# Rebalancing of the MLP step across engines, with weight splitting carried over from one block to the next, and a new PSUM placement for three-bank score tiles

A Trainium2 kernel in raw Bass, reviewed for correctness before it was run.

## The reference

~~~python
import math
import jax, jax.numpy as jnp
from jax import lax
import numpy as np
D_MODEL = 1024
BATCH = 1
SEQ = 2048
DEPTH = 1
CHUNK = 64
Q_BLOCK = 128
N_MIXERS = 3
D_FF = 4 * D_MODEL
EPS = 1e-6
A_HEADS = 8
A_HEAD_DIM = D_MODEL // (2 * A_HEADS)
A_V_DIM = 2 * A_HEAD_DIM
POOL_WINDOWS = (2, 4, 8, 16)
POOL_GROUP = D_MODEL // len(POOL_WINDOWS)
C_HEADS = 8
C_HEAD_DIM = D_MODEL // C_HEADS
C_KV_HEADS = 2
IDX_HEADS = 8
IDX_DIM = 64
TOPK_MAX = 256
C_SPLIT_SIZES = (C_HEADS * C_HEAD_DIM, C_KV_HEADS * C_HEAD_DIM, C_KV_HEADS * C_HEAD_DIM,
                 IDX_HEADS * IDX_DIM, IDX_DIM, IDX_HEADS)
C_IN = sum(C_SPLIT_SIZES)
kernel_name = "hybrid_diffattn_pool_dsa_trunk"
def _n_layers_of(mixer):
    return len([i for i in range(DEPTH) if i % N_MIXERS == mixer])
def rms_norm(x, g):
    xf = x.astype(jnp.float32)
    y = xf * lax.rsqrt(jnp.mean(xf * xf, axis=-1, keepdims=True) + EPS)
    return (y * g.astype(jnp.float32)).astype(x.dtype)
def diff_attention(h, w_in, q_g, k_g, lq1, lk1, lq2, lk2, sub_g, w_out, lambda_init):
    B, S, _ = h.shape
    H, Dh = A_HEADS, A_HEAD_DIM
    q, k, v = jnp.split(h @ w_in, 3, axis=-1)
    q = rms_norm(q.reshape(B, S, H, 2, Dh), q_g)
    k = rms_norm(k.reshape(B, S, H, 2, Dh), k_g)
    v = v.reshape(B, S, H, A_V_DIM)
    f32 = jnp.float32
    lam = (jnp.exp(jnp.sum(lq1.astype(f32) * lk1.astype(f32)))
           - jnp.exp(jnp.sum(lq2.astype(f32) * lk2.astype(f32))) + lambda_init)
    nb = S // Q_BLOCK
    qb = q.reshape(B, nb, Q_BLOCK, H, 2, Dh).transpose(1, 0, 2, 3, 4, 5)
    key_chunk = jnp.arange(S) // CHUNK
    scale = Dh ** -0.5
    def block(args):
        qi, bi = args
        q_chunk = (bi * Q_BLOCK + jnp.arange(Q_BLOCK)) // CHUNK
        mask = key_chunk[None, :] <= q_chunk[:, None]
        s = jnp.einsum('bqhmd,bshmd->bhmqs', qi, k).astype(f32) * scale
        s = jnp.where(mask, s, -jnp.inf)
        p = jax.nn.softmax(s, axis=-1)
        pd = (p[:, :, 0] - lam * p[:, :, 1]).astype(v.dtype)
        return jnp.einsum('bhqs,bshe->bqhe', pd, v)
    o = lax.map(block, (qb, jnp.arange(nb)))
    o = o.transpose(1, 0, 2, 3, 4).reshape(B, S, H, A_V_DIM)
    o = rms_norm(o, sub_g) * (1.0 - lambda_init)
    return o.reshape(B, S, H * A_V_DIM) @ w_out
def pool_mixer(h, w_group, scale):
    B, S, D = h.shape
    hf = h.astype(jnp.float32)
    cs = jnp.pad(jnp.cumsum(hf, axis=1), ((0, 0), (1, 0), (0, 0)))
    t = jnp.arange(S)
    outs = []
    for g, w in enumerate(POOL_WINDOWS):
        c = cs[:, :, g * POOL_GROUP:(g + 1) * POOL_GROUP]
        prev = jnp.pad(c, ((0, 0), (w - 1, 0), (0, 0)))[:, :S]
        count = jnp.minimum(t + 1, w).astype(jnp.float32)
        mean = (c[:, 1:] - prev) / count[None, :, None]
        outs.append(mean - hf[:, :, g * POOL_GROUP:(g + 1) * POOL_GROUP])
    pooled = jnp.stack(outs, axis=2).astype(h.dtype)
    y = jnp.einsum('bsgc,gce->bsge', pooled, w_group).reshape(B, S, D)
    return y * scale
def dsa_attention(h, w_in, q_g, k_g, w_out):
    B, S, _ = h.shape
    H, G, Dh = C_HEADS, C_KV_HEADS, C_HEAD_DIM
    R = H // G
    f32 = jnp.float32
    offsets = list(np.cumsum(C_SPLIT_SIZES)[:-1])
    q, k, v, iq, ik, iw = jnp.split(h @ w_in, offsets, axis=-1)
    q = rms_norm(q.reshape(B, S, G, R, Dh), q_g)
    k = rms_norm(k.reshape(B, S, G, Dh), k_g)
    v = v.reshape(B, S, G, Dh)
    iq = iq.reshape(B, S, IDX_HEADS, IDX_DIM)
    iw = iw * (IDX_HEADS ** -0.5)
    topk = min(TOPK_MAX, S // 4)
    nb = S // Q_BLOCK
    qb = q.reshape(B, nb, Q_BLOCK, G, R, Dh).transpose(1, 0, 2, 3, 4, 5)
    iqb = iq.reshape(B, nb, Q_BLOCK, IDX_HEADS, IDX_DIM).transpose(1, 0, 2, 3, 4)
    iwb = iw.reshape(B, nb, Q_BLOCK, IDX_HEADS).transpose(1, 0, 2, 3)
    key_chunk = jnp.arange(S) // CHUNK
    def block(args):
        qi, iqi, iwi, bi = args
        q_chunk = (bi * Q_BLOCK + jnp.arange(Q_BLOCK)) // CHUNK
        admissible = key_chunk[None, :] <= q_chunk[:, None]
        logits = jnp.einsum('bqhd,bsd->bqhs', iqi, ik).astype(f32) * (IDX_DIM ** -0.5)
        score = jnp.einsum('bqh,bqhs->bqs', iwi.astype(f32), jax.nn.relu(logits))
        score = jnp.where(admissible[None], score, -jnp.inf)
        _, idx = lax.top_k(score, topk)
        valid = (idx // CHUNK) <= q_chunk[None, :, None]
        k_sel = jax.vmap(lambda kk, ii: kk[ii])(k, idx)
        v_sel = jax.vmap(lambda vv, ii: vv[ii])(v, idx)
        s = jnp.einsum('bqgrd,bqjgd->bqgrj', qi, k_sel).astype(f32) * (Dh ** -0.5)
        s = jnp.where(valid[:, :, None, None, :], s, -jnp.inf)
        p = jax.nn.softmax(s, axis=-1).astype(v.dtype)
        return jnp.einsum('bqgrj,bqjgd->bqgrd', p, v_sel)
    o = lax.map(block, (qb, iqb, iwb, jnp.arange(nb)))
    o = o.transpose(1, 0, 2, 3, 4, 5).reshape(B, S, H * Dh)
    return o @ w_out
def setup_inputs(seed: int = 0) -> dict:
    key = jax.random.key(seed)
    ks = jax.random.split(key, 24)
    f32 = jnp.float32
    nA, nB, nC = _n_layers_of(0), _n_layers_of(1), _n_layers_of(2)
    def w(k, shape, fan_in, gain=1.0):
        return jax.random.normal(k, shape, f32) * (gain * fan_in ** -0.5)
    def g(k, shape):
        return 1.0 + 0.02 * jax.random.normal(k, shape, f32)
    def lam(k, shape):
        return 0.1 * jax.random.normal(k, shape, f32)
    return {
        "x": jax.random.normal(ks[0], (BATCH, SEQ, D_MODEL), f32),
        "norm1_g": g(ks[1], (DEPTH, D_MODEL)),
        "norm2_g": g(ks[2], (DEPTH, D_MODEL)),
        "a_w_in": w(ks[3], (nA, D_MODEL, 3 * D_MODEL), D_MODEL),
        "a_q_norm_g": g(ks[4], (nA, A_HEAD_DIM)),
        "a_k_norm_g": g(ks[5], (nA, A_HEAD_DIM)),
        "a_lambda_q1": lam(ks[6], (nA, A_HEAD_DIM)),
        "a_lambda_k1": lam(ks[7], (nA, A_HEAD_DIM)),
        "a_lambda_q2": lam(ks[8], (nA, A_HEAD_DIM)),
        "a_lambda_k2": lam(ks[9], (nA, A_HEAD_DIM)),
        "a_subln_g": g(ks[10], (nA, A_V_DIM)),
        "a_w_out": w(ks[11], (nA, A_HEADS * A_V_DIM, D_MODEL), A_HEADS * A_V_DIM, 0.5),
        "b_w_group": w(ks[12], (nB, len(POOL_WINDOWS), POOL_GROUP, POOL_GROUP), POOL_GROUP),
        "b_scale": g(ks[13], (nB, D_MODEL)),
        "c_w_in": w(ks[14], (nC, D_MODEL, C_IN), D_MODEL),
        "c_q_norm_g": g(ks[15], (nC, C_HEAD_DIM)),
        "c_k_norm_g": g(ks[16], (nC, C_HEAD_DIM)),
        "c_w_out": w(ks[17], (nC, C_HEADS * C_HEAD_DIM, D_MODEL), C_HEADS * C_HEAD_DIM, 0.5),
        "mlp_w1": w(ks[18], (DEPTH, D_MODEL, D_FF), D_MODEL),
        "mlp_w2": w(ks[19], (DEPTH, D_FF, D_MODEL), D_FF, 0.5),
    }
def reference(x, norm1_g, norm2_g, a_w_in, a_q_norm_g, a_k_norm_g, a_lambda_q1, a_lambda_k1,
              a_lambda_q2, a_lambda_k2, a_subln_g, a_w_out, b_w_group, b_scale, c_w_in,
              c_q_norm_g, c_k_norm_g, c_w_out, mlp_w1, mlp_w2):
    h = x
    for i in range(DEPTH):
        m, j = i % N_MIXERS, i // N_MIXERS
        u = rms_norm(h, norm1_g[i])
        if m == 0:
            lambda_init = 0.8 - 0.6 * math.exp(-0.3 * i)
            y = diff_attention(u, a_w_in[j], a_q_norm_g[j], a_k_norm_g[j], a_lambda_q1[j],
                               a_lambda_k1[j], a_lambda_q2[j], a_lambda_k2[j], a_subln_g[j],
                               a_w_out[j], lambda_init)
        elif m == 1:
            y = pool_mixer(u, b_w_group[j], b_scale[j])
        else:
            y = dsa_attention(u, c_w_in[j], c_q_norm_g[j], c_k_norm_g[j], c_w_out[j])
        h = h + y
        u = rms_norm(h, norm2_g[i])
        h = h + jnp.square(jax.nn.relu(u @ mlp_w1[i])) @ mlp_w2[i]
    return h
_drawn_inputs = setup_inputs
def setup_inputs(seed=0):
    import zlib
    import numpy as np
    out = dict(_drawn_inputs(seed))
    spreads = {}
    factors = {'norm1_g': 3.651,
     'norm2_g': 4.854,
     'a_q_norm_g': 7.743,
     'a_k_norm_g': 6.673,
     'a_lambda_q1': 5.427,
     'a_lambda_k2': 8.0,
     'a_subln_g': 6.43}
    for name, (base, spread) in spreads.items():
        noise = np.random.default_rng([zlib.crc32(name.encode()), seed]).standard_normal(out[name].shape)
        drawn = base * np.exp(spread * noise) if base else spread * noise
        out[name] = __import__('jax').numpy.asarray(drawn.astype(out[name].dtype))
    for name, factor in factors.items():
        out[name] = (out[name] * factor).astype(out[name].dtype)
    return out
~~~

## The kernel before

This version passed the check below.

Parts that the change does not touch are left out, as marked.

~~~python
from contextlib import ExitStack
import concourse.bass as bass
from concourse import mybir
F32 = mybir.dt.float32
F32R = mybir.dt.float32r
BF16 = mybir.dt.bfloat16
ACT = mybir.ActivationFunctionType
ALU = mybir.AluOpType
AX = mybir.AxisListType
P = 128
S, D, DFF = 2048, 1024, 4096
H, DH = 8, 64
HD = 2 * DH
NT = S // P
KT = D // P
HALF = KT // 2
BANK = 512
TPB = BANK // P
EPS = 1e-6
SCALE = DH ** -0.5
LAMBDA_INIT = 0.2
MASKED = -1e30
US = 4
BIG = 8
def banks_of(t):
    return t // TPB + 1
def bank_width(t, bank):
    return min(BANK, (t + 1) * P - bank * BANK)
def pieces_of(t, m):
    nb = banks_of(t)
    if nb == 1:
        return [(0, 1, 2 * m + t % 2)]
    if nb == 2:
        return [(0, 2, 2 * m)]
    if nb == 3:
        return [(2, 1, 3), (0, 2, 0)] if m else [(0, 2, 0), (2, 1, 2)]
    return [(0, 2, 0), (2, 2, 2)]
def piece_keys(t, first, banks):
    return slice(first * BANK, min((first + banks) * BANK, (t + 1) * P))
def count_of(t):
    return len(pieces_of(t, 0))
GROUPS = sum(banks_of(t) for t in range(NT))
PIECES = sum(count_of(t) for t in range(NT))
WIDE = sum(count_of(t) for t in range(NT) if count_of(t) > 1)
def split(a):
    return a // NT, a % NT
def group_count(a, n):
    h, t = split(a)
    return h * GROUPS + sum(banks_of(i) for i in range(t)) + n + 1
def groups_through(a):
    return group_count(a, banks_of(a % NT) - 1)
# ... lines 52 to 62 left out
def last_users():
    users, held = {}, {}
    for a in range(H * NT):
        for m in range(2):
            for k, (first, banks, place) in enumerate(pieces_of(a % NT, m)):
                users[a, m, k] = [held[b] for b in range(place, place + banks) if b in held]
                for b in range(place, place + banks):
                    held[b] = (a, m, k)
    return users
LAST_USERS = last_users()
def turn_order():
    order = [("qk", n) for n in range(NT)]
    for a in range(H * NT):
        h, j = split(a)
        qk = [("qk", a + NT - 1)] if a and a + NT - 1 < H * NT else []
        p = [("p", a - 1, n) for n in range(banks_of((a - 1) % NT))] if a else []
        order += qk + p if j >= BIG else p + qk
    order += [("p", H * NT - 1, n) for n in range(banks_of(NT - 1))]
    return order
TURNS = {what: i for i, what in enumerate(turn_order())}
TURN_LIST = list(TURNS)
CT = 8
CHUNKS = NT // CT
FT = 4
def attention_steps(nc, x, norm1_g, w_in, q_g, k_g, lambdas, w_out, o_dram, u_dram, u_ring, kv0,
                    w_out_raw, w_out_hi, w_out_lo):
    with ExitStack() as ctx:
        def sb(name, shape, dt=F32):
            return ctx.enter_context(nc.sbuf_tensor(name, shape, dt))
        def ps(name, shape):
            return ctx.enter_context(nc.psum_tensor(name, shape, F32))
        def sem(name):
            return ctx.enter_context(nc.semaphore(name))
# ... lines 96 to 156 left out
        u_stored = [sem(f"u_stored{n}") for n in range(US)]
        u_loaded = [sem(f"u_loaded{n}") for n in range(US)]
        w_loaded = [sem(f"w_loaded{n}") for n in range(4)]
        w_hi_set, w_lo_set = sem("w_hi_set"), [sem(f"w_lo_set{n}") for n in range(4)]
# ... lines 161 to 178 left out
        ALL = H * NT
# ... lines 180 to 191 left out
        def act_split_weights(act, hp, pieces):
            for n in pieces:
                if hp:
                    act.wait_ge(proj_half, 2 * hp * NT - (1 if n < 2 else 0))
                act.wait_ge(w_loaded[n], (hp + 1) * 48)
                act.activation(w_piece(w_hi, n), raw_piece(n), ACT.Copy).then_inc(w_hi_set, 1)
        def low_weights(engine, hp, n):
            engine.wait_ge(w_hi_set, hp * 4 + n + 1)
            engine.tensor_tensor(w_piece(w_lo, n), raw_piece(n), w_piece(w_hi, n).bitcast(F32), ALU.subtract)\
                .then_inc(w_lo_set[n], 1)
        def pe_project(pe, n, half, quarters=(0, 1)):
            hp, j = split(n)
            if quarters[0] == 0:
# ... lines 205 to 209 left out
                if hp == 0:
                    pe.wait_ge(u_lo_set, n + 1)
                else:
                    pe.wait_ge(u_loaded[n % US], 16 * ((n - NT) // US + 1))
            u = u_ring[:, n % US]
            for q in quarters:
# ... lines 216 to 253 left out
        def act_v(act, n):
# ... lines 255 to 258 left out
            act.activation(v_s[hp % 2][:, j, 0:HD], qkv[:, n % 2, 2 * HD:3 * HD], ACT.Copy).then_inc(v_hi_set, 1)
        def low_v(engine, n):
            hp, j = split(n)
            v = v_s[hp % 2]
            engine.wait_ge(v_hi_set, n + 1)
            engine.tensor_tensor(v[:, j, HD:2 * HD], qkv[:, n % 2, 2 * HD:3 * HD],
                                 v[:, j, 0:HD].bitcast(F32), ALU.subtract).then_inc(v_lo_set, 1)
        def slot_of(*what):
            return TURNS[what] % 2
# ... lines 268 to 276 left out
        def pe_turn_qk(pe, n):
# ... lines 278 to 283 left out
            last.then_inc(qk_turned, 1)
        def turned(slot, g, rows=slice(0, P)):
            return turn[rows, slot, g * 2 * P:(g + 1) * 2 * P].rearrange("p (m r) -> p m r", m=2)
        def act_turned_qk(act, n):
# ... lines 288 to 394 left out
        def dve_turned_p(dve, a, n):
            g, width = group_count(a, n), bank_width(a % NT, n)
            dve.wait_ge(pt_hi_set, g)
            dve.tensor_tensor(pt_lo[:, g % 2, 0:width], turn[:, slot_of("p", a, n), 0:width],
                              pt_hi[:, g % 2, 0:width].bitcast(F32), ALU.subtract).then_inc(pt_lo_set, 1)
        def pe_values(pe, a, n):
            h, t = split(a)
# ... lines 402 to 445 left out
        def store_output(sp, a):
            h, t = split(a)
            sp.wait_ge(o_normed, a + 1)
            sp.dma_start(o_dram[t * P:(t + 1) * P, h * HD:(h + 1) * HD], o_sum[:, a % 2, :])\
              .then_inc(o_stored[a % 2], 16)
        def load_u(sp, n):
            sp.wait_ge(proj_half, 2 * (n - US) + 2)
            if n - NT < US:
                sp.wait_ge(u_stored[n % US], 16 * (NT // US))
            sp.dma_start(u_ring[:, n % US].rearrange("p a k r -> p (a k r)").bitcast(F32), u_dram[n % NT])\
              .then_inc(u_loaded[n % US], 16)
        with nc.Block() as block:
            @block.sync
# ... lines 459 to 505 left out
            def _(pool):
# ... lines 507 to 531 left out
                def split_w_out(kt):
                    pool.wait_ge(w_out_hi_set, kt + 1)
                    pool.tensor_tensor(w_out_lo[:, kt, :], w_out_raw[:, kt, :],
                                       w_out_hi[:, kt, :].bitcast(F32), ALU.subtract).then_inc(w_out_lo_set, 1)
                def small_step(a, n):
                    j = a % NT
# ... lines 538 to 691 left out
            def _(dve):
# ... lines 693 to 698 left out
                def low_u(j):
                    dve.wait_ge(u_hi_set, j + 1)
                    dve.tensor_tensor(u_ring[:, j % US, 1].rearrange("p k r -> p (k r)"),
                                      flat[:, (j % 2) * D:(j % 2 + 1) * D],
                                      u_ring[:, j % US, 0].rearrange("p k r -> p (k r)").bitcast(F32),
                                      ALU.subtract).then_inc(u_lo_set, 1)
                dve.memset(qk_sq[:, :, DH:DH + 1], EPS).then_inc(eps_set, 1)
                dve.wait_ge(g1_loaded, 16)
# ... lines 707 to 721 left out
                dve.wait_ge(lam_step, 2)
                dve.tensor_tensor(lam_d[:, :], lam_e[:, 1:2], lam_e[:, 0:1], ALU.subtract).then_inc(lam_step, 1)
                dve.wait_ge(lam_step, 3)
                dve.tensor_scalar(neg_lam[:, :], lam_d[:, :], LAMBDA_INIT, None, ALU.subtract)\
# ... lines 726 to 896 left out
def output_step(nc, x, o_dram, sub_g, norm2_g, h_dram, u2_dram, w_hi, w_lo, u4,
                w1, w1_raw, w1_loaded):
    with ExitStack() as ctx:
        def sb(name, shape, dt=F32):
            return ctx.enter_context(nc.sbuf_tensor(name, shape, dt))
        def sem(name):
            return ctx.enter_context(nc.semaphore(name))
# ... lines 904 to 920 left out
        o_turn = ctx.enter_context(nc.psum_tensor("o_turn", [P, D], F32))
        u_turn = ctx.enter_context(nc.psum_tensor("u_turn", [P, D], F32))
        product = ctx.enter_context(nc.psum_tensor("product", [P, 2, D], F32))
# ... lines 924 to 934 left out
        LAST = NT // 2 - 1
        def rounds(engine, tile):
            for r in range(CT // 2 + 1):
                for q in range(2):
# ... lines 939 to 942 left out
            for q in range(2):
                tile(LAST, q)
        def static(r, value):
            return isinstance(r, int) and r == value
        def kept(r, q):
# ... lines 948 to 954 left out
        with nc.Block() as block:
            @block.sync
            def _(sp):
# ... lines 958 to 965 left out
                def store_u(r, q):
# ... lines 967 to 970 left out
                    sp.wait_ge(u_lo_set, r * 2 + q + 1)
                    sp.dma_start(u2_dram[0, at, :], u_hi[:, q, :].bitcast(F32)).then_inc(u_stored[q], 16)
                    sp.dma_start(u2_dram[1, at, :], u_lo[:, q, :].bitcast(F32)).then_inc(u_stored[q], 16)
                def tile(r, q):
                    ats = {"this": rows(r, q), "next": rows(r + 1, q)}
# ... lines 976 to 979 left out
                    if not static(r, LAST):
                        load(r + 1, q, ats["next"])
                with nc.allow_non_contiguous_dma("a gain, once"):
                    sp.dma_start(g_raw[:, :], sub_g.rearrange("a d -> d a")).then_inc(gain_loaded, 16)
                load(0, 0, rows(0, 0))
# ... lines 985 to 990 left out
                for q in range(2):
                    sp.wait_ge(h_stored[q], 16 * NT // 2)
                    sp.wait_ge(u_stored[q], 32 * ((NT - CT) // 2 + 1))
            @block.gpsimd
            def _(pool):
                pool.memset(ident[:, :], 0.0).then_inc(ident_set, 1)
# ... lines 997 to 1010 left out
                rounds(pool, tile)
            @block.scalar
            def _(act):
                def split_o(r, q):
                    n = r * 2 + q
                    act.wait_ge(o_turned, n + 1)
                    if not static(r, 0):
                        act.wait_ge(multiplied, 2 * (n - 1))
                    act.activation(ot_hi[:, q, :], o_turn[:, :], ACT.Copy, scale=g_o[:, :]).then_inc(ot_hi_set, 1)
                def split_u(r, q):
                    act.wait_ge(u_turned, r * 2 + q + 1)
                    if not kept(r, q):
                        act.wait_ge(u_stored[q], 32 * (r - CT // 2 + 1))
                    act.activation(split_target(u_hi, 0, r, q), u_turn[:, :], ACT.Copy).then_inc(u_hi_set, 1)
                def tile(r, q):
                    n = r * 2 + q
                    if not (static(r, 0) and q == 0):
                        split_u(*before(r, q))
                    if not (static(r, LAST) and q == 1):
                        split_o(*after(r, q))
                    act.wait_ge(h_set, n + 1)
                    if not static(r, 0):
                        act.wait_ge(h_var_set, n - 1)
                        act.wait_ge(u_turned, n - 1)
# ... lines 1035 to 1042 left out
                split_u(LAST, 1)
            @block.vector
            def _(dve):
                def split_o(r, q):
                    n = r * 2 + q
                    dve.wait_ge(ot_hi_set, n + 1)
                    dve.scalar_tensor_tensor(ot_lo[:, q, :], o_turn[:, :], g_o[:, :], ot_hi[:, q, :].bitcast(F32),
                                             ALU.mult, ALU.subtract).then_inc(ot_lo_set, 1)
                def norm_u(r, q):
                    n = r * 2 + q
# ... lines 1053 to 1055 left out
                def split_u(r, q):
                    dve.wait_ge(u_hi_set, r * 2 + q + 1)
                    dve.tensor_tensor(split_target(u_lo, 1, r, q), u_turn[:, :],
                                      split_target(u_hi, 0, r, q).bitcast(F32), ALU.subtract)\
                       .then_inc(u_lo_set, 1)
                def tile(r, q):
                    n = r * 2 + q
                    if not (static(r, 0) and q == 0):
                        norm_u(*before(r, q))
                        split_u(*before(r, q))
                    if not (static(r, LAST) and q == 1):
                        split_o(*after(r, q))
                    dve.wait_ge(multiplied, 2 * n + 2)
                    dve.wait_ge(x_loaded[q], 16 * (r + 1))
                    dve.wait_ge(h_stored[q], 16 * r)
                    if not static(r, 0):
                        dve.wait_ge(u_normed, n - 1)
                    dve.tensor_tensor(h_out[:, q, :], product[:, q, :], x_in[:, q, :], ALU.add).then_inc(h_set, 1)
                for q in range(2):
                    dve.memset(u_lo[:, q, 0:1].bitcast(F32), 0.0).then_inc(u_stored[q], 32)
                split_o(0, 0)
                dve.wait_ge(g2_loaded, 16)
                rounds(dve, tile)
                norm_u(LAST, 1)
                split_u(LAST, 1)
            @block.tensor
            def _(pe):
                def turn_o(r, q):
# ... lines 1084 to 1098 left out
                def half(r, q, dh):
                    cols = slice(dh * BANK, (dh + 1) * BANK)
                    if dh == 0:
                        pe.wait_ge(ot_lo_set, r * 2 + q + 1)
                        if not static(r, 0):
                            pe.wait_ge(h_set, r * 2 + q - 1)
                    for kt in range(KT):
# ... lines 1106 to 1110 left out
                def tile(r, q):
                    half(r, q, 0)
                    if not (static(r, 0) and q == 0):
                        turn_u(*before(r, q))
                    if not (static(r, LAST) and q == 1):
                        turn_o(*after(r, q))
                    half(r, q, 1)
# ... lines 1118 to 1121 left out
PRODUCTS = ("a11 b11", "a12 b21", "s2 t2", "s1 t1", "s3 t3", "s4 b22", "a22 t4")
NP = len(PRODUCTS)
X_BANKS, Y_BANKS = 0, 4
BANKS_OF_PRODUCT = (X_BANKS, Y_BANKS, X_BANKS, Y_BANKS, X_BANKS, Y_BANKS, X_BANKS)
STARTS = (True, True, False, True, False, False, False)
QUARTER_OF_Y = ((0, 0), (0, 0), (0, 1), (1, 1), (1, 1), (0, 1), (1, 0))
ADDED_BEFORE = tuple(max((i for i in range(p) if QUARTER_OF_Y[i] == QUARTER_OF_Y[p]), default=None)
                     for p in range(NP))
LAST_ADDED = {quarter: p for p, quarter in enumerate(QUARTER_OF_Y)}
S3, S2, S1, S4 = 1, 2, 3, 4
T1, T3, T2, T4 = 1, 2, 3, 4
def mlp_step(nc, h_dram, u2_dram, w1, w2, out, y, hid, a_hi, a_lo, u4, w1_raw, w1_loaded):
    with ExitStack() as ctx:
        def sb(name, shape, dt=F32):
            return ctx.enter_context(nc.sbuf_tensor(name, shape, dt))
        def sem(name):
            return ctx.enter_context(nc.semaphore(name))
        NB = DFF // (FT * P)
        NH = CT * P // BANK
        E = FT * NH
        ADDS = 2 * NP
        W1N = FT
        BS = 3
        u_hi = u4[:, 0, :, :].rearrange("p t (k r) -> p t k r", k=KT)
        u_lo = u4[:, 1, :, :].rearrange("p t (k r) -> p t k r", k=KT)
        w1_hi = sb("w1_hi", [P, 2, KT, P], F32R)
        w1_lo = sb("w1_lo", [P, 2, KT, P], F32R)
        w2_raw = sb("w2_raw", [P, 2, 2, 2, BANK])
        b_hi = sb("b_hi", [P, BS, 2, BANK], F32R)
        b_lo = sb("b_lo", [P, BS, 2, BANK], F32R)
        s2 = sb("s2", [P, 2, BANK])
        t2 = sb("t2", [P, 2, BANK])
        relu = sb("relu", [P, 2, BANK])
        banks = ctx.enter_context(nc.psum_tensor("banks", [P, 8, BANK], F32))
        def hidden(fh, th):
            return hid[:, 2 * fh:2 * fh + 2, th * BANK:(th + 1) * BANK]
        def raw(fh, dh):
            return w2_raw[:, fh, dh]
        a11, a21, a12, a22 = hidden(0, 0), hidden(0, 1), hidden(1, 0), hidden(1, 1)
        b11, b12, b21, b22 = raw(0, 0), raw(0, 1), raw(1, 0), raw(1, 1)
        FULL_A = (a11, a12, s2[:, :, :], a21, a11, a12, a22)
        FULL_B = (b11, b21, t2[:, :, :], b11, b12, b22, b21)
        u_loaded = [sem(f"u4_loaded{n}") for n in range(NH)]
        y_loaded, y_stored = sem("y_loaded"), sem("y_stored")
        b_loaded = [[sem(f"b{fh + 1}{dh + 1}_loaded") for dh in range(2)] for fh in range(2)]
        w1_hi_set, w1_lo_set = sem("w1_hi_set"), sem("w1_lo_set")
        b_hi_set, b_lo_set, t_set = sem("b_hi_set"), sem("b_lo_set"), sem("t_set")
        a_hi_set, a_lo_set, s_set = sem("a_hi_set"), sem("a_lo_set"), sem("s_set")
        hid_done, relu_set, hid_set = sem("hid_done"), sem("relu_set"), sem("hid_set")
        y_done, y_added = sem("y_done"), sem("y_added")
        w1_view = w1.rearrange("(kt p) f -> p kt f", p=P)
        w2_view = w2.rearrange("(ft p) d -> p ft d", p=P)
        u_view = u2_dram.rearrange("a (t p) d -> a p t d", p=P)
        h_view = h_dram.rearrange("(t p) d -> p t d", p=P)
        def blocks(engine, block):
            for c in range(CHUNKS):
                block(0, c * NB, c)
                with engine.Fori(1, NB) as b:
                    block(b, b + c * NB, None)
        def static(it, value):
            return isinstance(it, int) and it == value
        def wait(engine, semaphore, value):
            if not (isinstance(value, int) and value <= 0):
                engine.wait_ge(semaphore, value)
        def wait_before(engine, semaphore, it, value):
            if not static(it, 0):
                engine.wait_ge(semaphore, value)
        with nc.Block() as block:
            @block.sync
            def _(sp):
                def at(value):
                    return value if isinstance(value, int) else sp.snap(value)
                def loads(b, it, chunk):
                    w1_cols = [bass.ds(at(b * (FT * P) + n * P), P) for n in range(FT)]
                    w2_tiles = [bass.ds(at(b * FT + 2 * fh), 2) for fh in range(2)]
                    def load_w1(n):
                        if static(it, 0) and n < 2:
                            return
                        sp.wait_ge(w1_lo_set, it * W1N + n - 1)
                        sp.dma_start(w1_raw[:, n % 2, :, :], w1_view[:, :, w1_cols[n]])\
                          .then_inc(w1_loaded[n % 2], 16)
                    def load_b(fh, dh, last_user):
                        wait_before(sp, b_lo_set, it, it * NP - NP + last_user + 1)
                        sp.dma_start(raw(fh, dh), w2_view[:, w2_tiles[fh], dh * BANK:(dh + 1) * BANK])\
                          .then_inc(b_loaded[fh][dh], 16)
                    load_b(0, 0, 3)
                    load_b(0, 1, 4)
                    load_b(1, 0, 6)
                    load_b(1, 1, 5)
                    for n in range(FT):
                        load_w1(n)
                blocks(sp, loads)
            @block.gpsimd
            def _(pool):
                def split_w1(it, n):
                    pool.wait_ge(w1_hi_set, it * W1N + n + 1)
                    pool.tensor_tensor(w1_lo[:, n % 2, :, :], w1_raw[:, n % 2, :, :],
                                       w1_hi[:, n % 2, :, :].bitcast(F32), ALU.subtract).then_inc(w1_lo_set, 1)
                def low_b(it, p):
                    pool.wait_ge(b_hi_set, it * NP + p + 1)
                    pool.tensor_tensor(b_lo[:, p % BS], FULL_B[p], b_hi[:, p % BS].bitcast(F32), ALU.subtract)\
                        .then_inc(b_lo_set, 1)
                def body(b, it, chunk):
                    split_w1(it, 0)
                    split_w1(it, 1)
                    low_b(it, 0)
                    low_b(it, 1)
                    pool.wait_ge(b_loaded[0][1], it * 16 + 16)
                    pool.wait_ge(b_lo_set, it * NP + 1)
                    pool.tensor_tensor(b11, b12, b11, ALU.subtract).then_inc(t_set, 1)
                    split_w1(it, 2)
                    pool.wait_ge(b_loaded[1][1], it * 16 + 16)
                    pool.wait_ge(t_set, it * 4 + T1)
                    pool.tensor_tensor(b12, b22, b12, ALU.subtract).then_inc(t_set, 1)
                    pool.tensor_tensor(t2[:, :, :], b22, b11, ALU.subtract).then_inc(t_set, 1)
                    pool.wait_ge(t_set, it * 4 + T2)
                    pool.wait_ge(b_lo_set, it * NP + 2)
                    pool.tensor_tensor(b21, b21, t2[:, :, :], ALU.subtract).then_inc(t_set, 1)
                    split_w1(it, 3)
                    for p in range(2, NP):
                        low_b(it, p)
                blocks(pool, body)
            @block.scalar
            def _(act):
                def load_u(c):
                    for n in range(NH):
                        tiles = slice(n * TPB, (n + 1) * TPB)
                        for a, u in enumerate((u_hi, u_lo)):
                            act.dma_start(u[:, tiles, :, :].rearrange("p t k r -> p t (k r)").bitcast(F32),
                                          u_view[a, :, (c - 1) * CT + n * TPB:(c - 1) * CT + (n + 1) * TPB, :])\
                               .then_inc(u_loaded[n], 16)
                def store_y(c):
                    for t in range(CT):
                        last = max(LAST_ADDED[t // TPB, dh] for dh in range(2))
                        act.wait_ge(y_added, ((c + 1) * NB - 1) * ADDS + 2 * last + t % TPB // 2 + 1)
                        row = (c * CT + t) * P
                        act.dma_start(out[row:row + P, :], y[:, t, :]).then_inc(y_stored, 16)
                def split_w1(it, n):
                    act.wait_ge(w1_loaded[n % 2], 16 * (it * 2 + n // 2 + 1))
                    if n >= 2:
                        act.wait_ge(hid_done, it * E + (n - 1) * NH)
                    else:
                        wait(act, hid_done, it * E)
                    act.activation(w1_hi[:, n % 2, :, :], w1_raw[:, n % 2, :, :], ACT.Copy).then_inc(w1_hi_set, 1)
                def high_a(it, p):
                    if p >= 2:
                        act.wait_ge(y_done, it * ADDS + 2 * (p - 2) + 2)
                    else:
                        wait(act, y_done, it * ADDS)
                    if p < 2:
                        act.wait_ge(hid_set, it * E + (3, 7)[p])
                    elif p < 6:
                        act.wait_ge(s_set, it * 4 + (S2, S1, S3, S4)[p - 2])
                    else:
                        act.wait_ge(hid_set, it * E + E)
                    act.activation(a_hi[:, p % 2], FULL_A[p], ACT.Copy).then_inc(a_hi_set, 1)
                def high_b(it, p):
                    if p >= BS:
                        act.wait_ge(y_done, it * ADDS + 2 * (p - BS) + 2)
                    else:
                        wait(act, y_done, it * ADDS)
                    if p in (0, 1, 5):
                        fh, dh = {0: (0, 0), 1: (1, 0), 5: (1, 1)}[p]
                        act.wait_ge(b_loaded[fh][dh], it * 16 + 16)
                    else:
                        act.wait_ge(t_set, it * 4 + {2: T2, 3: T1, 4: T3, 6: T4}[p])
                    act.activation(b_hi[:, p % BS], FULL_B[p], ACT.Copy).then_inc(b_hi_set, 1)
                def body(b, it, chunk):
                    if chunk:
                        act.wait_ge(hid_done, it * E)
                        load_u(chunk)
                    split_w1(it, 0)
                    split_w1(it, 1)
                    if chunk is not None:
                        if chunk:
                            store_y(chunk - 1)
                            act.wait_ge(y_stored, 16 * CT * chunk)
                        act.dma_start(y[:, :, :], h_view[:, chunk * CT:(chunk + 1) * CT, :]).then_inc(y_loaded, 16)
                    high_b(it, 0)
                    high_b(it, 1)
                    for j in range(FT):
                        for n in range(NH):
                            e = j * NH + n
                            act.wait_ge(hid_done, it * E + e + 1)
                            wait(act, hid_set, it * E + e - 1)
                            act.activation(relu[:, n, :], banks[:, (Y_BANKS + e) % 8, :], ACT.Relu)\
                               .then_inc(relu_set, 1)
                            if j % 2 and n == 0:
                                high_a(it, j // 2)
                        if j + 2 < FT:
                            split_w1(it, j + 2)
                    high_b(it, 2)
                    for p in range(2, NP):
                        high_a(it, p)
                        if p + 1 < NP:
                            high_b(it, p + 1)
                blocks(act, body)
                store_y(CHUNKS - 1)
                act.wait_ge(y_stored, 16 * NT)
            @block.vector
            def _(dve):
                def low_a(it, p):
                    dve.wait_ge(a_hi_set, it * NP + p + 1)
                    dve.tensor_tensor(a_lo[:, p % 2], FULL_A[p], a_hi[:, p % 2].bitcast(F32), ALU.subtract)\
                       .then_inc(a_lo_set, 1)
                def square(it, j, n):
                    e = j * NH + n
                    dve.wait_ge(relu_set, it * E + e + 1)
                    dve.scalar_tensor_tensor(hid[:, j, n * BANK:(n + 1) * BANK], banks[:, (Y_BANKS + e) % 8, :],
                                             0.0, relu[:, n, :], ALU.max, ALU.mult).then_inc(hid_set, 1)
                def add(it, p, half):
                    th, dh = QUARTER_OF_Y[p]
                    tiles = slice(th * TPB + 2 * half, th * TPB + 2 * half + 2)
                    part = y[:, tiles, dh * BANK:(dh + 1) * BANK]
                    at = BANKS_OF_PRODUCT[p] + 2 * half
                    dve.wait_ge(y_done, it * ADDS + 2 * p + half + 1)
                    if ADDED_BEFORE[p] is not None:
                        dve.wait_ge(y_added, it * ADDS + 2 * ADDED_BEFORE[p] + half + 1)
                    else:
                        wait_before(dve, y_added, it, it * ADDS - ADDS + 2 * LAST_ADDED[th, dh] + half + 1)
                    dve.tensor_tensor(part, banks[:, at:at + 2, :], part, ALU.add).then_inc(y_added, 1)
                def body(b, it, chunk):
                    square(it, 0, 0)
                    square(it, 0, 1)
                    square(it, 1, 0)
                    low_a(it, 0)
                    square(it, 1, 1)
                    dve.wait_ge(hid_set, it * E + 4)
                    dve.wait_ge(a_lo_set, it * NP + 1)
                    dve.tensor_tensor(a11, a11, a21, ALU.subtract).then_inc(s_set, 1)
                    square(it, 2, 0)
                    square(it, 2, 1)
                    square(it, 3, 0)
                    low_a(it, 1)
                    square(it, 3, 1)
                    dve.wait_ge(hid_set, it * E + E)
                    dve.wait_ge(s_set, it * 4 + S3)
                    dve.tensor_tensor(s2[:, :, :], a22, a11, ALU.subtract).then_inc(s_set, 1)
                    dve.tensor_tensor(a21, a21, a22, ALU.add).then_inc(s_set, 1)
                    if chunk is not None:
                        dve.wait_ge(y_loaded, 16 * (chunk + 1))
                    for p in range(NP):
                        add(it, p, 0)
                        add(it, p, 1)
                        if p + 2 < NP:
                            low_a(it, p + 2)
                        if p == 0:
                            dve.wait_ge(s_set, it * 4 + S2)
                            dve.wait_ge(a_lo_set, it * NP + 2)
                            dve.tensor_tensor(a12, a12, s2[:, :, :], ALU.subtract).then_inc(s_set, 1)
                blocks(dve, body)
            @block.tensor
            def _(pe):
                def product(it, p):
                    pe.wait_ge(b_lo_set, it * NP + p + 1)
                    pe.wait_ge(a_lo_set, it * NP + p + 1)
                    for half in range(2):
                        if p == 0:
                            pe.wait_ge(hid_set, it * E + 4 + 2 * half + 2)
                        elif p >= 2:
                            pe.wait_ge(y_added, it * ADDS + 2 * (p - 2) + half + 1)
                        for t in (2 * half, 2 * half + 1):
                            for f in range(2):
                                for a, b in ((a_hi, b_hi), (a_hi, b_lo), (a_lo, b_hi)):
                                    last = pe.matmul(banks[:, BANKS_OF_PRODUCT[p] + t, :],
                                                     a[:, p % 2, f, t * P:(t + 1) * P], b[:, p % BS, f, :],
                                                     start=(STARTS[p] and f == 0 and a is a_hi and b is b_hi),
                                                     stop=(f == 1 and a is a_lo), skip_group_check=True)
                        last.then_inc(y_done, 1)
                def body(b, it, chunk):
                    for j in range(FT):
                        pe.wait_ge(w1_lo_set, it * W1N + j + 1)
                        for n in range(NH):
                            e = j * NH + n
                            if chunk and j == 0:
                                pe.wait_ge(u_loaded[n], 32 * chunk)
                            wait_before(pe, y_added, it, it * ADDS - ADDS + 2 * (5 if e < 4 else 6) + e % 4 // 2 + 1)
                            for kt in range(KT):
                                for w, u in ((w1_hi, u_hi), (w1_hi, u_lo), (w1_lo, u_hi)):
                                    last = pe.matmul(banks[:, (Y_BANKS + e) % 8, :], w[:, j % 2, kt, :],
                                                     u[:, n * TPB:(n + 1) * TPB, kt, :],
                                                     start=(kt == 0 and w is w1_hi and u is u_hi),
                                                     stop=(kt == KT - 1 and w is w1_lo))
                            last.then_inc(hid_done, 1)
                    for p in range(NP):
                        product(it, p)
                blocks(pe, body)
def build_program(nc, x, norm1_g, norm2_g, a_w_in, a_q_norm_g, a_k_norm_g, a_lambda_q1, a_lambda_k1,
                  a_lambda_q2, a_lambda_k2, a_subln_g, a_w_out, mlp_w1, mlp_w2, out):
    scratch = nc.dram_tensor("rows_scratch", [2, S, D], F32).ap()
    h_dram, o_dram = scratch[0], scratch[1]
    u_dram = nc.dram_tensor("u_scratch", [NT, P, 2 * D], F32).ap()
    u2_dram = nc.dram_tensor("u2_scratch", [2, S - CT * P, D], F32).ap()
    base, half = -(-nc.sbuf_base // 32) * 32, KT * D * 4
    with nc.sbuf_tensor("place", [P, 2 * half // 4], F32):
# ... lines 1417 to 1421 left out
        w_out_raw = at("w_out_raw", [P, KT, D], F32, half)
        y = at("y", [P, CT, D], F32, 0)
        hid = at("hid", [P, FT, CT * P], F32, half)
        a_hi = at("a_hi", [P, 2, 2, BANK], F32R, half + half // 2)
        a_lo = at("a_lo", [P, 2, 2, BANK], F32R, half + half // 4 * 3)
        attention_steps(nc, x[0], norm1_g, a_w_in[0], a_q_norm_g, a_k_norm_g,
                        [a_lambda_q1, a_lambda_k1, a_lambda_q2, a_lambda_k2], a_w_out[0], o_dram, u_dram,
                        u_ring, kv0, w_out_raw, w_out_hi, w_out_lo)
        with (nc.sbuf_tensor("u4", [P, 2, CT, D], F32R) as u4,
              nc.sbuf_tensor("w1_raw", [P, 2, KT, P], F32) as w1_raw,
              nc.semaphore("w1_loaded0") as loaded0, nc.semaphore("w1_loaded1") as loaded1):
            output_step(nc, x[0], o_dram, a_subln_g, norm2_g, h_dram, u2_dram, w_out_hi, w_out_lo, u4,
                        mlp_w1[0], w1_raw, [loaded0, loaded1])
            mlp_step(nc, h_dram, u2_dram, mlp_w1[0], mlp_w2[0], out[0], y, hid, a_hi, a_lo, u4,
                     w1_raw, [loaded0, loaded1])
_INS = ["x", "norm1_g", "norm2_g", "a_w_in", "a_q_norm_g", "a_k_norm_g", "a_lambda_q1", "a_lambda_k1",
        "a_lambda_q2", "a_lambda_k2", "a_subln_g", "a_w_out", "mlp_w1", "mlp_w2"]
def kernel(**inputs):
    import numpy as _np
    import concourse.bacc as _bacc
    from concourse.bass_utils import run_bass_kernel_spmd as _run
    nc = _bacc.Bacc("TRN2", target_bir_lowering=False, num_devices=1)
    arrays, args = {}, []
    for name in _INS:
        a = _np.ascontiguousarray(inputs[name])
        arrays[f"in_{name}"] = a
        args.append(nc.dram_tensor(f"in_{name}", a.shape, mybir.dt.from_np(a.dtype), kind="ExternalInput").ap())
    out = nc.dram_tensor("out", (1, S, D), F32, kind="ExternalOutput").ap()
# ... lines 1450 to 1453 left out
~~~

## The change

The MLP step moves the low parts of the `a` operands to GpSimd and the low parts of the `b` operands to VectorE. The first two `w1` splits of block `it + 1` are done during block `it`, so the PE does not wait at a block's start. The second chunk's `u` load goes to the SP queue, and the last block is peeled off the loop so that nothing is prefetched past the end. In attention, score tiles of three banks alternate which bank pair holds the wide piece, so the wide pieces of consecutive tiles of three banks do not queue for the same banks.

~~~diff
--- before.py
+++ after.py
@@ -32,9 +32,10 @@
         return [(0, 1, 2 * m + t % 2)]
     if nb == 2:
         return [(0, 2, 2 * m)]
     if nb == 3:
-        return [(2, 1, 3), (0, 2, 0)] if m else [(0, 2, 0), (2, 1, 2)]
+        wide, narrow = (2, 0) if t % 2 else (0, 2)
+        return [(2, 1, narrow + 1), (0, 2, wide)] if m else [(0, 2, wide), (2, 1, narrow)]
     return [(0, 2, 0), (2, 2, 2)]
 def piece_keys(t, first, banks):
     return slice(first * BANK, min((first + banks) * BANK, (t + 1) * P))
 def count_of(t):
@@ -1175,10 +1176,11 @@
         h_view = h_dram.rearrange("(t p) d -> p t d", p=P)
         def blocks(engine, block):
             for c in range(CHUNKS):
                 block(0, c * NB, c)
-                with engine.Fori(1, NB) as b:
+                with engine.Fori(1, NB - (c == CHUNKS - 1)) as b:
                     block(b, b + c * NB, None)
+            block(NB - 1, CHUNKS * NB - 1, None)
         def static(it, value):
             return isinstance(it, int) and it == value
         def wait(engine, semaphore, value):
             if not (isinstance(value, int) and value <= 0):
@@ -1190,8 +1192,15 @@
             @block.sync
             def _(sp):
                 def at(value):
                     return value if isinstance(value, int) else sp.snap(value)
+                def load_u(c):
+                    for n in range(NH):
+                        tiles = slice(n * TPB, (n + 1) * TPB)
+                        for a, u in enumerate((u_hi, u_lo)):
+                            sp.dma_start(u[:, tiles, :, :].rearrange("p t k r -> p t (k r)").bitcast(F32),
+                                         u_view[a, :, (c - 1) * CT + n * TPB:(c - 1) * CT + (n + 1) * TPB, :])\
+                              .then_inc(u_loaded[n], 16)
                 def loads(b, it, chunk):
                     w1_cols = [bass.ds(at(b * (FT * P) + n * P), P) for n in range(FT)]
                     w2_tiles = [bass.ds(at(b * FT + 2 * fh), 2) for fh in range(2)]
                     def load_w1(n):
@@ -1203,66 +1212,67 @@
                     def load_b(fh, dh, last_user):
                         wait_before(sp, b_lo_set, it, it * NP - NP + last_user + 1)
                         sp.dma_start(raw(fh, dh), w2_view[:, w2_tiles[fh], dh * BANK:(dh + 1) * BANK])\
                           .then_inc(b_loaded[fh][dh], 16)
+                    load_w1(0)
+                    load_w1(1)
+                    if chunk:
+                        sp.wait_ge(hid_done, it * E)
+                        load_u(chunk)
                     load_b(0, 0, 3)
                     load_b(0, 1, 4)
                     load_b(1, 0, 6)
                     load_b(1, 1, 5)
-                    for n in range(FT):
-                        load_w1(n)
+                    load_w1(2)
+                    load_w1(3)
                 blocks(sp, loads)
             @block.gpsimd
             def _(pool):
                 def split_w1(it, n):
                     pool.wait_ge(w1_hi_set, it * W1N + n + 1)
                     pool.tensor_tensor(w1_lo[:, n % 2, :, :], w1_raw[:, n % 2, :, :],
                                        w1_hi[:, n % 2, :, :].bitcast(F32), ALU.subtract).then_inc(w1_lo_set, 1)
-                def low_b(it, p):
-                    pool.wait_ge(b_hi_set, it * NP + p + 1)
-                    pool.tensor_tensor(b_lo[:, p % BS], FULL_B[p], b_hi[:, p % BS].bitcast(F32), ALU.subtract)\
-                        .then_inc(b_lo_set, 1)
+                def low_a(it, p):
+                    pool.wait_ge(a_hi_set, it * NP + p + 1)
+                    pool.tensor_tensor(a_lo[:, p % 2], FULL_A[p], a_hi[:, p % 2].bitcast(F32), ALU.subtract)\
+                        .then_inc(a_lo_set, 1)
                 def body(b, it, chunk):
-                    split_w1(it, 0)
-                    split_w1(it, 1)
-                    low_b(it, 0)
-                    low_b(it, 1)
+                    if static(it, 0):
+                        split_w1(it, 0)
+                        split_w1(it, 1)
                     pool.wait_ge(b_loaded[0][1], it * 16 + 16)
                     pool.wait_ge(b_lo_set, it * NP + 1)
                     pool.tensor_tensor(b11, b12, b11, ALU.subtract).then_inc(t_set, 1)
                     split_w1(it, 2)
                     pool.wait_ge(b_loaded[1][1], it * 16 + 16)
                     pool.wait_ge(t_set, it * 4 + T1)
                     pool.tensor_tensor(b12, b22, b12, ALU.subtract).then_inc(t_set, 1)
+                    low_a(it, 0)
                     pool.tensor_tensor(t2[:, :, :], b22, b11, ALU.subtract).then_inc(t_set, 1)
                     pool.wait_ge(t_set, it * 4 + T2)
                     pool.wait_ge(b_lo_set, it * NP + 2)
                     pool.tensor_tensor(b21, b21, t2[:, :, :], ALU.subtract).then_inc(t_set, 1)
                     split_w1(it, 3)
-                    for p in range(2, NP):
-                        low_b(it, p)
+                    low_a(it, 1)
+                    if not static(it, CHUNKS * NB - 1):
+                        split_w1(it + 1, 0)
+                    low_a(it, 2)
+                    if not static(it, CHUNKS * NB - 1):
+                        split_w1(it + 1, 1)
+                    for p in range(3, NP):
+                        low_a(it, p)
                 blocks(pool, body)
             @block.scalar
             def _(act):
-                def load_u(c):
-                    for n in range(NH):
-                        tiles = slice(n * TPB, (n + 1) * TPB)
-                        for a, u in enumerate((u_hi, u_lo)):
-                            act.dma_start(u[:, tiles, :, :].rearrange("p t k r -> p t (k r)").bitcast(F32),
-                                          u_view[a, :, (c - 1) * CT + n * TPB:(c - 1) * CT + (n + 1) * TPB, :])\
-                               .then_inc(u_loaded[n], 16)
                 def store_y(c):
                     for t in range(CT):
                         last = max(LAST_ADDED[t // TPB, dh] for dh in range(2))
                         act.wait_ge(y_added, ((c + 1) * NB - 1) * ADDS + 2 * last + t % TPB // 2 + 1)
                         row = (c * CT + t) * P
                         act.dma_start(out[row:row + P, :], y[:, t, :]).then_inc(y_stored, 16)
                 def split_w1(it, n):
                     act.wait_ge(w1_loaded[n % 2], 16 * (it * 2 + n // 2 + 1))
-                    if n >= 2:
-                        act.wait_ge(hid_done, it * E + (n - 1) * NH)
-                    else:
-                        wait(act, hid_done, it * E)
+                    wait(act, hid_done, it * E + (n - 1) * NH)
                     act.activation(w1_hi[:, n % 2, :, :], w1_raw[:, n % 2, :, :], ACT.Copy).then_inc(w1_hi_set, 1)
                 def high_a(it, p):
                     if p >= 2:
                         act.wait_ge(y_done, it * ADDS + 2 * (p - 2) + 2)
@@ -1286,13 +1296,11 @@
                     else:
                         act.wait_ge(t_set, it * 4 + {2: T2, 3: T1, 4: T3, 6: T4}[p])
                     act.activation(b_hi[:, p % BS], FULL_B[p], ACT.Copy).then_inc(b_hi_set, 1)
                 def body(b, it, chunk):
-                    if chunk:
-                        act.wait_ge(hid_done, it * E)
-                        load_u(chunk)
-                    split_w1(it, 0)
-                    split_w1(it, 1)
+                    if static(it, 0):
+                        split_w1(it, 0)
+                        split_w1(it, 1)
                     if chunk is not None:
                         if chunk:
                             store_y(chunk - 1)
                             act.wait_ge(y_stored, 16 * CT * chunk)
@@ -1309,22 +1317,27 @@
                             if j % 2 and n == 0:
                                 high_a(it, j // 2)
                         if j + 2 < FT:
                             split_w1(it, j + 2)
-                    high_b(it, 2)
+                        if j == 2:
+                            high_b(it, 2)
+                            if not static(it, CHUNKS * NB - 1):
+                                split_w1(it + 1, 0)
                     for p in range(2, NP):
                         high_a(it, p)
                         if p + 1 < NP:
                             high_b(it, p + 1)
+                        if p == 2 and not static(it, CHUNKS * NB - 1):
+                            split_w1(it + 1, 1)
                 blocks(act, body)
                 store_y(CHUNKS - 1)
                 act.wait_ge(y_stored, 16 * NT)
             @block.vector
             def _(dve):
-                def low_a(it, p):
-                    dve.wait_ge(a_hi_set, it * NP + p + 1)
-                    dve.tensor_tensor(a_lo[:, p % 2], FULL_A[p], a_hi[:, p % 2].bitcast(F32), ALU.subtract)\
-                       .then_inc(a_lo_set, 1)
+                def low_b(it, p):
+                    dve.wait_ge(b_hi_set, it * NP + p + 1)
+                    dve.tensor_tensor(b_lo[:, p % BS], FULL_B[p], b_hi[:, p % BS].bitcast(F32), ALU.subtract)\
+                       .then_inc(b_lo_set, 1)
                 def square(it, j, n):
                     e = j * NH + n
                     dve.wait_ge(relu_set, it * E + e + 1)
                     dve.scalar_tensor_tensor(hid[:, j, n * BANK:(n + 1) * BANK], banks[:, (Y_BANKS + e) % 8, :],
@@ -1340,21 +1353,18 @@
                     else:
                         wait_before(dve, y_added, it, it * ADDS - ADDS + 2 * LAST_ADDED[th, dh] + half + 1)
                     dve.tensor_tensor(part, banks[:, at:at + 2, :], part, ALU.add).then_inc(y_added, 1)
                 def body(b, it, chunk):
-                    square(it, 0, 0)
-                    square(it, 0, 1)
-                    square(it, 1, 0)
-                    low_a(it, 0)
-                    square(it, 1, 1)
-                    dve.wait_ge(hid_set, it * E + 4)
-                    dve.wait_ge(a_lo_set, it * NP + 1)
-                    dve.tensor_tensor(a11, a11, a21, ALU.subtract).then_inc(s_set, 1)
-                    square(it, 2, 0)
-                    square(it, 2, 1)
-                    square(it, 3, 0)
-                    low_a(it, 1)
-                    square(it, 3, 1)
+                    low_b(it, 0)
+                    low_b(it, 1)
+                    for j in range(FT):
+                        for n in range(NH):
+                            square(it, j, n)
+                        if j == 2:
+                            dve.wait_ge(hid_set, it * E + 4)
+                            dve.wait_ge(a_lo_set, it * NP + 1)
+                            dve.tensor_tensor(a11, a11, a21, ALU.subtract).then_inc(s_set, 1)
+                            low_b(it, 2)
                     dve.wait_ge(hid_set, it * E + E)
                     dve.wait_ge(s_set, it * 4 + S3)
                     dve.tensor_tensor(s2[:, :, :], a22, a11, ALU.subtract).then_inc(s_set, 1)
                     dve.tensor_tensor(a21, a21, a22, ALU.add).then_inc(s_set, 1)
@@ -1362,14 +1372,14 @@
                         dve.wait_ge(y_loaded, 16 * (chunk + 1))
                     for p in range(NP):
                         add(it, p, 0)
                         add(it, p, 1)
-                        if p + 2 < NP:
-                            low_a(it, p + 2)
                         if p == 0:
                             dve.wait_ge(s_set, it * 4 + S2)
                             dve.wait_ge(a_lo_set, it * NP + 2)
                             dve.tensor_tensor(a12, a12, s2[:, :, :], ALU.subtract).then_inc(s_set, 1)
+                        if p + BS < NP:
+                            low_b(it, p + BS)
                 blocks(dve, body)
             @block.tensor
             def _(pe):
                 def product(it, p):
~~~

## The check

The check is the build for the chip, then a run in the instruction-level simulator with its race detector on. The run must end, and the outputs must be finite and agree with the reference within bounds. The ways it can end:

A. it passes
B. a data race: two accesses to the same memory (SBUF, PSUM or DRAM) that nothing orders, a PSUM bank conflict among them
C. a semaphore race: a wait that different increments can meet, or an increment or clear that is not ordered with a wait and can change what the wait sees
D. deadlock or hang: instructions wait on each other for ever, whether the build finds the cycle, the simulator stops, or the run times out
E. NaN or inf turns up in an output or on the way
F. wrong values: finite, but they differ from the reference by more than the check allows
G. a read of memory that was never written or still holds another tile's data, or an access out of bounds
H. the build refuses the kernel: no space, an operand or instruction that the hardware rules do not allow, or a check of the builder such as low-precision accumulation
I. the chip stops the program with an error

## The review, before the run

**Trip counts.** `NB` is 8, `CHUNKS` 2, `E` 8, `ADDS` 14. `blocks` runs `it` = 0, a loop over 1–7, 8, a loop over 9–14, and a static 15. Only the static 15 skips `split_w1(it + 1, ...)`, on both ACT and Pool, and only `it` = 0 does its own first two splits. `w1_hi_set` and `w1_lo_set` therefore still rise in the order (it,0), (it,1), (it,2), (it,3).

**w1 buffers.**
- The new wait `it * E + (n - 1) * NH` for (it+1, 0) is 8·it+6, so the PE has finished j=2, the last reader of slot 0. For (it+1, 1) it is 8·it+8, so j=3 is done. At `it` 0 the values are −2 and 0, and `wait` skips them.
- `load_w1(0)` of the next block waits for `w1_lo_set` ≥ 4·it+3, after Pool read slot 0 of `w1_raw`. The loaded counts still match `16 * (it * 2 + n // 2 + 1)`.

**`low_a` on Pool, the place that deserves the least trust.** It reads `hid` and `s2`, which DVE rewrites, and DVE program order no longer protects them (before, too, it was waits that did).
- Next block's `square` on a11: DVE has passed `add(it, 6, 1)`, which waits for `y_done` 14·it+14. Product 6 waited for `a_lo_set` 7·it+7, so every `low_a` is finished.
- a11 ← s3 waits for `a_lo_set` ≥ 7·it+1. a12 ← s4 waits for ≥ 7·it+2. s1 overwrites a21, which only the s3 operation had read.
- The `a_lo` slots are guarded by ACT's `y_done` waits in `high_a`, passed on through `a_hi_set`.

**`low_b` on DVE.**
- Pool overwrites b11 after `b_lo_set` ≥ 7·it+1 and b21 after ≥ 7·it+2.
- The next block's write of t2 follows that block's first `b_lo_set` wait, so the previous `low_b(2)` is done.
- SP's reloads wait for the last low user. For b11, `low_b(3)` follows `low_b(2)`, which follows T2, so Pool's read of b11 is covered too. The same chain holds for b22 and b12; for b21, `low_b(6)` follows `high_b(6)`, which waits for T4.
- `b_lo` has three slots, and `high_b` waits for product p−3 or for the whole previous block.

**Deadlock walk of one block.**
- ACT does `high_b(0)` and `high_b(1)` before any relu, so DVE's leading `low_b(0)` and `low_b(1)` can finish before the squares.
- `high_a(0)` needs squares 0–2, whose relus precede it on ACT.
- Pool runs T1, split 2, T3, `low_a(0)`, T2. Then ACT's `high_b(2)` after j=2 can run, and DVE's s3 and `low_b(2)` follow.
- Only afterwards does ACT need square 6 for `high_a(1)`. PE's j=3 needs split 3, which Pool does after T4 and before `low_a(1)`.
- `split_w1(it + 1, 1)` on Pool follows `low_a(2)`. ACT emits its high half after `high_a(2)` and `high_b(3)`, which need only product 0 and S2/T1.
- In the tail, `low_b(p+3)` needs `y_done` for product p, already consumed by DVE's add. ACT first does `high_a(p+2)`, which needs that same product. No cycle is left.

**Chunk boundary.** SP loads w1 pieces 0 and 1 of block 8 before waiting for `hid_done` ≥ 64, so block 7's prefetch is not held up. The wait covers every PE read of the old `u4`. PE waits for 32 on each `u_loaded`, the sum of its two DMAs. The `y` store and reload stay on ACT with the same waits.

**PSUM.** Hidden banks, product banks and `start` flags are unchanged. Squares still rise e = 0..7, so the `hid_set` thresholds keep their meaning. Pool touches only SBUF.

**Attention placement.** For odd t the wide piece sits at 2–3 and the narrow ones at 0 and 1. `LAST_USERS` is computed from `pieces_of`, and two distinct users of a wide piece already occurred at t=12. Piece counts and order are the same. The code that consumes the table is not shown, so this is the remaining uncertainty.

**Dtypes and numerics.** The same subtractions write the same F32R tiles of matching [P, 2, 512] shape, so values should not move.

Chances: A 0.90, B 0.035, C 0.01, D 0.03, E 0.003, F 0.01, G 0.004, H 0.007, I 0.001.

Forecast: A

## The result

The version passed the check. It also gave the right result on a Trainium2 chip.

## Which parts matter

Each of these was run through the same check:

- the change without its part at lines 1220 to 1242 (from `def low_b(it, p):`) of the kernel before: failed with a data race ("RaceCondition: Single-core race (core 0) / WRITE(b_lo) without proper synchronization with prior op WRITE(b_lo) which is DVE instruction #1905, but this WRITE is only synchronized with DVE instructions through #1904. / Prior Instruction I-24717 : DVE TensorTensor wait:S[b_hi_set]>=1 out=[dt.float32r@b_lo_set:[[3072, 128], [1, 1024]]] in=[dt.float32@w2_raw_set:[[4096, 128], [1, 1024]], dt.float32@b_hi_set:[[3072, 128], [1, 1024]]] op=AluOpType.subtract  update:S[b_lo_set]++1")
- the change without its part at lines 1246 to 1294 (from `def load_u(c):`) of the kernel before: failed with a data race ("RaceCondition: Single-core race (core 0) / READ(w1_raw) without proper synchronization with prior op WRITE(w1_raw) that updates w1_loaded0 to 64, but this READ only waited on w1_loaded0 >= 48. The prior op is SDMA packets on HWDGE queue of SP (qSPDynamicHW) engines 0,1,2,3,4,5,6,7,8,9,10,11,12,13,14,15 (#465 on engine 0). / Prior Instruction I-23790 :  SP DMACopy out=[dt.float32@w1_raw_set:[[2048, 128], [128, 8], [1, 128]], R64[SP_bcreg0_lo:SP_bcreg0_hi]] in=[dt.float32@in_mlp_w1_set:R[SP_tmp_23788][[4096, 128], [524288, 8], [1, 128]], R64[SP_bcreg0_lo:S")

## Why

The pass rests on two moves being complete on every engine involved, and both runs with a part left out show what half a move costs.

**Who writes `b_lo`.** After the change only VectorE runs `low_b`. Leaving out the Pool part puts Pool's old `low_b` back beside it. Both copies wait on `b_hi_set` for the same value and write `b_lo[:, p % BS]`, with nothing between them. The detector reported "WRITE(b_lo) without proper synchronization", with the prior write a DVE TensorTensor waiting `b_hi_set` >= 1. The text does not name the engine of the second write; Pool is the one that fits.

**Who splits the first two `w1` pieces.** `if static(it, 0):` keeps the split at the block's head to block 0. All other blocks are served by `split_w1(it + 1, 0)` and `split_w1(it + 1, 1)` one block earlier. With the ACT part left out, ACT splits those pieces twice for every block but block 0.

The reported read waited for `w1_loaded0` >= 48. That is `16 * (it * 2 + n // 2 + 1)` for block 1, piece 0. The write bringing 64 is block 1, piece 2, into the same slot. SP's wait in front of it is for `w1_lo_set` >= 5, which Pool's early split of block 1's piece 0 supplies. The message does not name the reader; ACT's second read at the head of block 1 fits.

**Early `w1_hi` overwrite.** `wait(act, hid_done, it * E + (n - 1) * NH)` gives 8·it+6 and 8·it+8 for the next block's two pieces. These are the ends of j=2 and j=3, the last PE readers of the two slots.

**`low_a` on Pool against VectorE's in-place updates.** The s3 write to a11 follows `dve.wait_ge(a_lo_set, it * NP + 1)`, and the s4 write to a12 follows the wait for `it * NP + 2`. The next block's squares follow `add(it, 6, 1)`, which needs product 6, which needs all seven `low_a`. The two `a_lo_set` waits used to be met by VectorE's own earlier instructions; now they order it behind GpSimd.

**Place of `high_b(2)`.** VectorE runs `low_b(it, 2)` before `square(it, 3, 0)`. ACT runs `high_b(it, 2)` at j=2, before `high_a(it, 1)` at j=3. At its old place after the loop, `high_b(2)` would come after `high_a(1)` on ACT. `high_a(1)` waits for `hid_set` 8·it+7, hence for that square, while VectorE would wait in front of the square for `high_b(2)`: a deadlock (not run).

**The last block.** The static block 15 skips the early splits. Without the skip ACT would wait for `w1_loaded[0]` >= 528, while sixteen blocks of two loads give 512 (not run).

**Attention placement.** `LAST_USERS` is computed from `pieces_of`, so the new places reach the table. Its consumers are in lines left out, and no run isolates this edit. No run isolates the move of `load_u` to SP either. The full run passed with both, but does not show how each is ordered. Nothing shown measures speed.

## On a chip

The version gave the right result on a Trainium2 chip, so no question of values is left open for that run, though one run does not cover every timing. The work moved to GpSimd reads SBUF beside VectorE instructions with two SBUF inputs, and the Trainium skill's "SBUF — State Buffer" page says such pairs block each other on the shared ports; that touches speed, which nothing shown measures.

## The review in hindsight

The forecast was right. The step that decided it was the first paragraph, which counts the trips and states that only `it` = 0 does its own first two splits and only block 15 skips the next ones. The run without the ACT part breaks the first of these.

The second deciding step was naming `low_a` on Pool as the least trusted place, because "DVE program order no longer protects them" (before, too, it was waits that did), and then finding the `a_lo_set` waits for the overwrites of a11 and a12 and the `y_done` wait for the next block's squares. The deadlock walk also put ACT's `high_b(2)` after j=2 and before ACT needs square 6 for `high_a(1)`, which is the order that prevents the cycle.

One thing is only implicit. The review does not say in so many words that each of `low_a` and `low_b` now exists on a single engine, the property that the run without the Pool part breaks. It left the attention consumers open, which is fair, since those lines are not shown.

## What to carry to other kernels

When work moves from one engine to another, check that the old engine no longer does it: a copy left behind wrote `b_lo` from two places here, and the detector called it a race. When a step is pulled forward into the previous trip, check that the original place runs only for the first trip. A step done twice can read a buffer that its first run has already released for reloading.
